# A change to a kernel

A Trainium2 kernel in raw Bass. Each change is traced through the code before it is run; then its result is given, and at the end why.

## The inputs

From the reference program:

~~~python
D_MODEL = 2048
BATCH = 1
SEQ = 256
DEPTH = 1
HEAD_DIM = 128
N_SB_HEADS = 8
N_NSA_HEADS = 8
N_NSA_KV = 2
NSA_GROUP = N_NSA_HEADS // N_NSA_KV
SB_WIDTH = N_SB_HEADS * HEAD_DIM
NSA_WIDTH = N_NSA_HEADS * HEAD_DIM
KV_WIDTH = N_NSA_KV * HEAD_DIM
MIX_WIDTH = SB_WIDTH + NSA_WIDTH
N_GATES = 3 * N_NSA_HEADS
IN_SPLITS = (SB_WIDTH, SB_WIDTH, SB_WIDTH, NSA_WIDTH, KV_WIDTH, KV_WIDTH, KV_WIDTH, KV_WIDTH, KV_WIDTH, KV_WIDTH, N_GATES)
IN_COLS = sum(IN_SPLITS)
Q_BLOCK = 128
CMP_BLOCK = 32
CMP_STRIDE = 16
CMP_HIDDEN = 256
SEL_BLOCK = 64
N_SELECT = 16
SEL_Q_CHUNK = 32
WINDOW = 512
N_BUCKETS = 32
MAX_DISTANCE = 128
PEER_HEADS = 8
PEER_N_KEYS = 128
PEER_N_EXPERTS = PEER_N_KEYS * PEER_N_KEYS
PEER_D_KEY = 256
PEER_TOPK = 16
PEER_TOKEN_CHUNK = 128
EPS = 1e-6
NEG = -1e30
BIG = 1e30
kernel_name = 'hybrid_sb_nsa_peer_layer'
_drawn_inputs = setup_inputs
def setup_inputs(seed: int = 0) -> dict:
    key = jax.random.key(seed)
    ks = jax.random.split(key, 19)
    f32 = jnp.float32
    L = DEPTH
    def nrm(k, shape, scale):
        return jax.random.normal(k, shape, f32) * scale
    def gain(k, shape):
        return 1.0 + 0.02 * jax.random.normal(k, shape, f32)
    return {
        'x': nrm(ks[0], (BATCH, SEQ, D_MODEL), 1.0),
        'norm1_g': gain(ks[1], (L, D_MODEL)),
        'w_in': nrm(ks[2], (L, D_MODEL, IN_COLS), D_MODEL ** -0.5),
        'cmp_pe': nrm(ks[3], (L, CMP_BLOCK, HEAD_DIM), 0.2),
        'cmp_k_w1': nrm(ks[4], (L, CMP_BLOCK * HEAD_DIM, CMP_HIDDEN), (CMP_BLOCK * HEAD_DIM) ** -0.5),
        'cmp_k_w2': nrm(ks[5], (L, CMP_HIDDEN, HEAD_DIM), CMP_HIDDEN ** -0.5),
        'cmp_v_w1': nrm(ks[6], (L, CMP_BLOCK * HEAD_DIM, CMP_HIDDEN), (CMP_BLOCK * HEAD_DIM) ** -0.5),
        'cmp_v_w2': nrm(ks[7], (L, CMP_HIDDEN, HEAD_DIM), CMP_HIDDEN ** -0.5),
        'q_norm_g': gain(ks[8], (L, HEAD_DIM)),
        'k_norm_g': gain(ks[9], (L, HEAD_DIM)),
        'rel_bias_table': nrm(ks[10], (N_BUCKETS, N_NSA_HEADS), 0.5),
        'sb_out_g': gain(ks[11], (L, SB_WIDTH)),
        'nsa_out_g': gain(ks[12], (L, NSA_WIDTH)),
        'w_out': nrm(ks[13], (L, MIX_WIDTH, D_MODEL), MIX_WIDTH ** -0.5),
        'norm2_g': gain(ks[14], (L, D_MODEL)),
        'peer_w_query': nrm(ks[15], (L, D_MODEL, PEER_HEADS * PEER_D_KEY), D_MODEL ** -0.5),
        'peer_sub_keys': nrm(ks[16], (L, PEER_HEADS, 2, PEER_N_KEYS, PEER_D_KEY // 2), (PEER_D_KEY // 2) ** -0.5),
        'peer_expert_u': nrm(ks[17], (L, PEER_N_EXPERTS, D_MODEL), D_MODEL ** -0.5),
        'peer_expert_v': nrm(ks[18], (L, PEER_N_EXPERTS, D_MODEL), 0.5),
    }
def setup_inputs(seed=0):
    import zlib
    import numpy as np
    out = dict(_drawn_inputs(seed))
    spreads = {}
    factors = {'q_norm_g': 3.388,
     'k_norm_g': 3.317,
     'sb_out_g': 28.928,
     'nsa_out_g': 29.453,
     'norm2_g': 16.037}
    for name, (base, spread) in spreads.items():
        noise = np.random.default_rng([zlib.crc32(name.encode()), seed]).standard_normal(out[name].shape)
        drawn = base * np.exp(spread * noise) if base else spread * noise
        out[name] = jnp.asarray(drawn.astype(out[name].dtype))
    for name, factor in factors.items():
        out[name] = (out[name] * factor).astype(out[name].dtype)
    return out
~~~

## The kernel

This version passes the check below. Parts that the changes do not touch are left out, as marked.

~~~python
from contextlib import ExitStack
import numpy as np
import concourse.bass as bass
from concourse import mybir
ALU = mybir.AluOpType
ACT = mybir.ActivationFunctionType
F32 = mybir.dt.float32
F32R = mybir.dt.float32r
U32 = mybir.dt.uint32
AX_X = mybir.AxisListType.X
P = 128
T = 256
D = 2048
TT = T // P
KC = D // P
HD = 128
NH = 8
NG = 2
GROUP = NH // NG
IN_COLS = 5656
EPS = 1e-6
NEG = -1e30
SCALE = HD ** -0.5
CMP_BLOCK, CMP_STRIDE, CMP_HIDDEN = 32, 16, 256
NC = (T - CMP_BLOCK) // CMP_STRIDE + 1
N_BUCKETS, MAX_DISTANCE = 32, 128
# ... lines 27 to 31 left out
COL_KCMP, COL_VCMP, COL_KSLC, COL_VSLC, COL_KWIN, COL_VWIN, COL_GATE = 4096, 4352, 4608, 4864, 5120, 5376, 5632
N_GATES = IN_COLS - COL_GATE
G_NORM1, G_NORM2, G_MIX, G_Q, G_K, G_PE = 0, 16, 32, 48, 49, 50
G_ALL = G_PE + CMP_BLOCK
RAW = 4
SPLIT = 2
STEP = 1024
CHUNK = 512
W_IN_CHUNKS = COL_GATE // CHUNK
STEPS_PER_CHUNK = D * CHUNK // P // STEP
# ... lines 42 to 50 left out
SP_IN = 0
# ... lines 52 to 56 left out
BIAS_W = 512
# ... lines 58 to 88 left out
def layer(nc, x, norm1_g, w_in, cmp_pe, cmp_k_w1, cmp_k_w2, cmp_v_w1, cmp_v_w2, q_norm_g, k_norm_g,
          rel_bias_table, sb_out_g, nsa_out_g, w_out, norm2_g, peer_w_query, peer_sub_keys,
          peer_expert_u, peer_expert_v, onehot, out):
    with ExitStack() as ctx:
        at_sbuf = {}
        def sb(name, shape, dt=F32):
# ... lines 95 to 97 left out
        def sem(name):
            if name not in sems:
                sems[name] = ctx.enter_context(nc.semaphore(name))
            return sems[name]
        bias_dram = nc.dram_tensor("bias_dram", [NH, SHIFTS, BIAS_W + 1], F32, kind="Internal").ap()
        big = sb("big", [P, BIG])
# ... lines 104 to 108 left out
        ident = sb("ident", [P, P])
# ... lines 110 to 119 left out
        ps = ctx.enter_context(nc.psum_tensor("ps", [P, 8, 512], F32))
        psf = ps[:, :, :].rearrange("p b n -> p (b n)")
        at = [0]
        def tiny(n):
            at[0] += n
            assert at[0] <= 320
            return small[:, at[0] - n:at[0]]
# ... lines 127 to 132 stand in the diff
        row_max = tiny(16)
        row_sum = tiny(16)
        coef = tiny(16)
        round_max = tiny(8).rearrange("p (r n) -> p r n", r=2)
        round_neg = tiny(8).rearrange("p (r n) -> p r n", r=2)
        round_sum = tiny(16).rearrange("p (r n) -> p r n", r=4)
        round_coef = tiny(8).rearrange("p (r n) -> p r n", r=2)
        has_block = tiny(1)
        kssq = tiny(2)
        krstd = tiny(2)
        minus_half = tiny(24)
# ... lines 144 to 149 left out
        X = part(TT * D).rearrange("p (t d) -> p t d", t=TT)
        A_PROJ = TT * D
        PROJ = part(TT * IN_COLS).rearrange("p (t n) -> p t n", t=TT)
        MIX = part(TT * D).rearrange("p (t d) -> p t d", t=TT)
        A_XN = A_PROJ + TT * IN_COLS + TT * D
        XN = part(TT * D).rearrange("p (t d) -> p t d", t=TT)
# ... lines 156 to 166 left out
        KVC = part(2 * NG * T).rearrange("p (b g n) -> p b g n", b=2, g=NG)
        W2S = part(512).rearrange("p (w n) -> p w n", w=4)
        neg_tri, neg_ones, before = part(P), part(P), part(P)
# ... lines 170 to 172 left out
        gain_rows = MIX[:, 0, 1536:1536 + P]
# ... lines 174 to 178 left out
        GATES_T = big[0:N_GATES, A_XN + 1312:A_XN + 1568]
# ... lines 180 to 183 left out
        ROWB = MIX[0:NH, 0, 0:BIAS_W]
        TABLE = MIX[0:N_BUCKETS, 0, 1024:1024 + NH]
        ONEHOT = MIX[0:N_BUCKETS, 1, 0:BIAS_W]
# ... lines 187 to 206 left out
        x_rows = x.rearrange("b (t p) d -> p (b t) d", p=P)
        out_rows = out.rearrange("b (t p) d -> p (b t) d", p=P)
        win_k = w_in[0].rearrange("(k p) n -> p k n", p=P)
# ... lines 210 to 213 left out
        hi_done, split_done, split_free = sem("hi_done"), sem("split_done"), sem("split_free")
        acc_free = sem("acc_free")
        cmp_used = sem("cmp_used")
        out_stored = sem("out_stored")
        gathered = [sem(f"gathered{i}") for i in range(RING)]
        head_step, dotted, added, pe_added = sem("head_step"), sem("dotted"), sem("added"), sem("pe_added")
        def row_here(eng, g):
# ... lines 221 to 226 stand in the diff
        def turned(use):
            return ht2 if use == 2 else ht
        def score_at(head, s):
            o = head % 2 * 2 * NKEYS + s * NKEYS
# ... lines 231 to 243 left out
        def _(sp):
            def load(slot, src, shape=None):
                dst = raw[:, slot, :]
                if shape:
                    dst = dst[:, 0:shape[0] * shape[1]].rearrange("p (a b) -> p a b", a=shape[0])
                sp.dma_start(dst, src).then_inc(raw_loaded[slot], 16)
            def chunk(src_k, c, signal, first):
                for s in range(STEPS_PER_CHUNK):
# ... lines 252 to 269 stand in the diff
                if s < RAW:
                    sp.wait_ge(split_done, SP_TAIL - RAW + s + 1)
                else:
                    sp.wait_ge(cmp_used, s - RAW + 1)
                w1 = (cmp_k_w1, cmp_v_w1)[s * 2 // CMP_STEPS][0].rearrange("(l p) n -> p l n", p=P)
                l = CMP_L * (s % (CMP_STEPS // 2))
                load(s % RAW, w1[:, l:l + CMP_L, :], (CMP_L, CMP_HIDDEN))
            for s in range(RAW):
                sp.wait_ge(cmp_used, CMP_STEPS - RAW + s + 1)
                load(s, wout_k[:, 2 * s:2 * s + 2, 0:CHUNK], (2, CHUNK))
            for s in range(RAW, STEPS_PER_CHUNK):
                sp.wait_ge(split_done, SP_OUT + s - RAW + 1)
                load(s % RAW, wout_k[:, 2 * s:2 * s + 2, 0:CHUNK], (2, CHUNK))
            sp.wait_ge(sem("nsa_out"), 1)
            sp.dma_start(SK, peer_sub_keys[0].rearrange("h s n d -> n (h s) d")).then_inc(sem("keys_loaded"), 16)
            sp.dma_start(gain_row2, norm2_g.broadcast_to([P, D])).then_inc(sem("gain_row_loaded"), 16)
            with sp.Fori(1, W_CHUNKS) as c:
                chunk(wout_k, c, split_done, c * STEPS_PER_CHUNK + SP_OUT - RAW)
            for n in range(STEPS_PER_CHUNK):
                h, q = divmod(n, HEAD_STEPS)
                sp.wait_ge(split_done, SP_QUERY + n - RAW + 1)
# ... lines 291 to 293 left out
            sp.wait_ge(sem("out_ready"), 1)
            sp.wait_ge(added, PICKS // 2)
            sp.dma_start(out_rows[:, 0, :], X[:, 0, :]).then_inc(out_stored, 16)
            sp.wait_ge(added, PICKS)
            sp.dma_start(out_rows[:, 1, V_PE:D], X[:, 1, V_PE:D]).then_inc(out_stored, 16)
            sp.wait_ge(sem("out_ready"), 2)
            sp.dma_start(out_rows[:, 1, 0:V_PE], X[:, 1, 0:V_PE]).then_inc(out_stored, 16)
            sp.wait_ge(out_stored, 16 * 3)
        @block.gpsimd
        def _(pool):
            made = sem("constants")
            pool.memset(ident[:], 0.0).then_inc(made, 1)
# ... lines 306 to 312 left out
            pool.affine_select(out=ident[:], in_=ident[:], compare_op=ALU.not_equal, fill=1.0, base=0,
# ... lines 314 to 316 left out
            pool.affine_select(out=before, in_=before, compare_op=ALU.is_gt, fill=0.0, base=0,
                               pattern=[[1, P]], channel_multiplier=-1).then_inc(made, 1)
            pool.affine_select(out=has_block, in_=has_block, compare_op=ALU.is_ge, fill=0.0, base=1 - CMP_BLOCK,
                               pattern=[[0, 1]], channel_multiplier=1).then_inc(made, 1)
# ... lines 321 to 329 stand in the diff
            for b in range(P // SHIFTS):
                pool.wait_ge(split_done, SP_IN + BIAS_AFTER + BIAS_APART * b)
# ... lines 332 to 337 stand in the diff
                pool.memset(PROJ[:, v, 0:CMP_BLOCK * 64], 0.0).then_inc(sem("blocks_cleared"), 1)
            power(3, nrstd[:, TT * NH:24])
            power(4, rstd[:, 0:TT])
            power(5, krstd[0:NC])
            power(6, rstd[:, TT:2 * TT])
            power(7, rstd[:, 0:TT])
# ... lines 344 to 350 left out
            for m in range(STEPS):
                if m < PICKS:
# ... lines 353 to 356 left out
                    pool.indirect_dma_start(ring[g % RING], None, u_table,
                                            bass.IndirectOffsetOnAxis(pick_row[:, m:m + 1], 0)).then_inc(gathered[g % RING], 16)
                if m >= LAG:
                    g = v_place(m - LAG)
                    ring_free(g)
                    pool.indirect_dma_start(ring[g % RING], None, v_table,
                                            bass.IndirectOffsetOnAxis(pick_row[:, m - LAG:m - LAG + 1], 0)).then_inc(gathered[g % RING], 16)
        @block.scalar
        def _(act):
            act_step = sem("act_step")
            steps = [0]
            def link(ins):
                steps[0] += 1
                ins.then_inc(act_step, 1)
                act.wait_ge(act_step, steps[0])
            def loaded_at(slot, uses):
                act.wait_ge(raw_loaded[slot], 16 * uses)
            def hi_steps(uses0, n0, a, b):
                for s in range(a, b):
                    loaded_at(s % RAW, uses0 + (s // RAW + 1))
                    act.wait_ge(split_free, n0 + s + 1)
                    act.activation(split_hi[:, s % SPLIT, :], raw[:, s % RAW, :], ACT.Copy).then_inc(hi_done, 1)
            def hi_product(raw0, n0, chunks):
                with act.Fori(0, chunks) as c:
                    hi_steps(c * 2 + raw0 // RAW, c * STEPS_PER_CHUNK + n0, SPLIT, STEPS_PER_CHUNK + SPLIT)
            def turned_hi(use, gain0, k0=0, k1=KC):
                for k in range(k0, k1):
                    if k % 2 == 0:
                        act.wait_ge(sem("rows_turned"), (KC // 2) * use + k // 2 + 1)
                    o = turned_at(use, k)
                    act.activation(turned(use)[:, k, 0:T], psf[:, o:o + T], ACT.Copy,
                                   scale=gain_cols[:, gain0 + k:gain0 + k + 1]).then_inc(sem("ht_hi"), 1)
            def squares(src, dst):
                act.activation(XN[:, 1, 0:src.shape[1]], src, ACT.Square, accum_out=dst).then_inc(sem("act_squares"), 1)
# ... lines 391 to 403 stand in the diff
            turned_hi(0, G_NORM1, 8, KC)
            hi_product(RAW_IN, SP_IN, FIRST_BESIDE)
            act.preload_act_table_set("natural_log_exp_and_others")
            for n in range(BESIDE_STEPS):
                g = FIRST_BESIDE * STEPS_PER_CHUNK + n
                if n >= SPLIT:
                    loaded(act, g % RAW, RAW_IN + g)
                    act.wait_ge(split_free, SP_IN + g + 1)
                    act.activation(split_hi[:, g % SPLIT, :], raw[:, g % RAW, :], ACT.Copy).then_inc(hi_done, 1)
                b = n // 12
                if n % 12 == 1:
                    act.wait_ge(sem("sb_turned"), b + 1)
                    act.activation(QKT[:, :, 0:T], ps[:, 4:8, 0:T], ACT.Copy, scale=SCALE).then_inc(sem("sb_q"), 1)
# ... lines 417 to 419 left out
                if n % 12 == 4:
                    act.wait_ge(sem("sb_abs"), b + 1)
                    act.activation(T1f, T1f, ACT.Exp, scale=-1.0).then_inc(sem("sb_exp_abs"), 1)
# ... lines 423 to 425 left out
                if n % 12 == 9:
                    act.wait_ge(sem("sb_cumsum"), b + 1)
                    act.activation(T1, ps[:, 4:8, 0:384], ACT.Exp).then_inc(sem("sb_exp"), 1)
            act.wait_ge(sem("tail_loaded"), 16)
            for s in range(TAIL_STEPS):
# ... lines 431 to 437 stand in the diff
                               scale=gain_cols[:, G_Q:G_Q + 1]).then_inc(sem("q_ready"), 1)
            q_out(0)
            scale_rows(4, MIX, 0, D // 2, 1)
            turned_hi(1, G_MIX, 0, 4)
            q_out(1)
            turned_hi(1, G_MIX, 4, 8)
            def round_exp(r):
                act.wait_ge(sem("ns_shifted"), r + 1)
                for h in range(2):
                    for t in range(TT):
                        v = T1r[:, r % 2, h, t * P:(1 + 2 * t) * P]
                        n = 2 * h + t
                        act.activation(v, v, ACT.Exp, bias=round_neg[:, r % 2, n:n + 1],
                                       accum_out=round_sum[:, r % 4, n:n + 1]).then_inc(sem("ns_exp"), 1)
            def round_turned(r):
# ... lines 453 to 455 left out
                act.activation(T2r[:, r % 2].rearrange("p b n -> p (b n)"), psf[:, 4 * 512:4 * 512 + 6 * P], ACT.Copy).then_inc(sem("ns_pt"), 1)
            for r in range(ROUNDS + 1):
# ... lines 458 to 464 left out
                if r == 2:
                    act.wait_ge(sem("hidden_turned"), 1)
                    act.activation(HGT.rearrange("p w n -> p (w n)"), ps[:, 7, 0:256], ACT.Copy).then_inc(sem("hidden_t"), 1)
                if r == 7:
                    act.wait_ge(sem("cmp_shifted"), 1)
                    act.activation(cmp_p, cmp_p, ACT.Exp).then_inc(sem("cmp_exp"), 1)
                if r == 4:
                    hi_steps(RAW_OUT // RAW, SP_OUT, 0, SPLIT)
            act.wait_ge(sem("cmp_p_turned"), 1)
            act.activation(PCT[0:NC].rearrange("p b n -> p (b n)"), psf[0:NC, 0:2048], ACT.Copy).then_inc(sem("cmp_pt"), 1)
            hi_steps(RAW_OUT // RAW, SP_OUT, SPLIT, SPLIT + 1)
# ... lines 476 to 482 stand in the diff
            for c in range(1, W_CHUNKS):
                for n in range(STEPS_PER_CHUNK):
                    hi_steps(c * 2 + RAW_OUT // RAW, c * STEPS_PER_CHUNK + SP_OUT, n, n + 1)
                    if c < 3 and n == 3:
                        act.wait_ge(sem("keys_turned"), c)
                        b = 6 if c == 1 else 4
                        act.activation(SKT[:, (c - 1) * NH:c * NH, :].rearrange("p w n -> p (w n)"), psf[:, b * 512:(b + 2) * 512],
                                       ACT.Copy).then_inc(sem("keys_ready"), 1)
                    if n == 5:
                        turned_hi(2, G_NORM2, 4 * (c - 1), 4 * c)
            hi_steps(RAW_QUERY // RAW, SP_QUERY, 0, SPLIT)
            turned_hi(2, G_NORM2, 12, KC)
            hi_steps(RAW_QUERY // RAW, SP_QUERY, SPLIT, STEPS_PER_CHUNK)
            def query_out(c):
                act.wait_ge(split_free, SP_QUERY + (c + 1) * STEPS_PER_CHUNK + 2)
                act.activation(PQT[:, 4 * c:4 * c + 4, :].rearrange("p w n -> p (w n)"), psf[:, 4 * 512:6 * 512], ACT.Copy).then_inc(sem("pq_ready"), 1)
            def head_exp(n):
# ... lines 500 to 502 left out
                act.activation(v, v, ACT.Exp, scale=rstd[:, t:t + 1], accum_out=exp_sum[:, n:n + 1]).then_inc(sem("head_exp"), 1)
            def head_gelu(n):
                act.wait_ge(dotted, (n + 1) * TOPK)
                t = n // NH
                act.activation(pick_act[:, n * TOPK:(n + 1) * TOPK], pick_dot[:, n * TOPK:(n + 1) * TOPK],
                               ACT.Gelu_apprx_tanh, scale=rstd[:, t:t + 1]).then_inc(sem("head_acted"), 1)
            def pick_diag(m):
# ... lines 510 to 513 left out
                act.activation(diag[:, m % DIAGS, :], ident[:, :], ACT.Copy, scale=pick_w[:, m:m + 1]).then_inc(sem("diag_made"), 1)
            act.wait_ge(sem("inverse_rms"), 7)
# ... lines 516 to 530 left out
        def _(dve):
            dve_step = sem("dve_step")
            steps = [0]
            def link(ins):
                steps[0] += 1
                ins.then_inc(dve_step, 1)
                dve.wait_ge(dve_step, steps[0])
            def flag(name, n=1):
                dve.sem_inc(sem(name), n)
            def lo(slot, n, width=STEP):
                dve.wait_ge(hi_done, n + 1)
                dve.tensor_tensor(split_lo[:, slot % SPLIT, 0:width], raw[:, slot, 0:width],
                                  split_hi[:, slot % SPLIT, 0:width].bitcast(F32), ALU.subtract).then_inc(split_done, 1)
            norms = [0]
            def inverse_rms(dst, sums, n):
                norms[0] += 1
                dve.tensor_scalar(dst, sums, 1.0 / n, EPS, ALU.mult, ALU.add).then_inc(sem("mean_square"), 1)
                dve.wait_ge(sem("inverse_rms"), norms[0])
            def squares(src, dst, dump=None):
                if dump is None:
                    dump = XN[:, 0, 0:src.shape[1]]
                return dve.tensor_tensor_reduce(dump, src, src, 1.0, 0.0, ALU.mult, ALU.add, dst)
            def scale_rows(src, a=0, b=D, r=0):
                dve.tensor_scalar(XN[:, 0, a:b], src[:, 0, a:b], rstd[:, r:r + 1], None, ALU.mult).then_inc(sem("rows_normed"), 1)
            def turned_lo(use, gain0, k0=0, k1=KC):
                for k in range(k0, k1):
                    o = turned_at(use, k)
                    if k % 2 == 0:
                        dve.wait_ge(sem("ht_hi"), KC * use + k + 2)
                    dve.scalar_tensor_tensor(out=turned(use)[:, k, T:2 * T], in0=psf[:, o:o + T],
                                             scalar=gain_cols[:, gain0 + k:gain0 + k + 1],
                                             in1=turned(use)[:, k, 0:T].bitcast(F32), op0=ALU.mult,
                                             op1=ALU.subtract).then_inc(sem("ht_lo"), 1)
            def bank_pair(parity, width):
# ... lines 565 to 580 stand in the diff
            turned_lo(0, G_NORM1, 8, KC)
            def in_chunk(c, parity, prev):
                for s in range(0 if prev else SPLIT, STEPS_PER_CHUNK):
                    lo(s % RAW, c * STEPS_PER_CHUNK + s + SP_IN)
                    if s == 1 and prev:
                        to_proj(c - 1, 1 - parity, c * STEPS_PER_CHUNK + SP_IN)
            q_rows = PROJ[:, :, COL_Q:COL_Q + NH * HD]
            gate = gates.rearrange("p (t h r) -> p t h r", t=TT, r=3)
            def q_squares(t):
                return dve.tensor_tensor(SQ[:, t * 1024:(t + 1) * 1024], q_rows[:, t, :], q_rows[:, t, :], ALU.mult)
            def k_squares():
                for b, col in enumerate((COL_KSLC, COL_KWIN)):
                    k_rows = PROJ[:, :, col:col + NG * HD]
                    ins = dve.tensor_tensor(SQK[:, b * 512:(b + 1) * 512].rearrange("p (t n) -> p t n", t=TT), k_rows, k_rows, ALU.mult)
                link(ins)
            def nsa_scales(a, b):
                link(dve.tensor_reduce(nssq[:, a:b], big[:, A_QT + a * HD:A_QT + b * HD].rearrange("p (h d) -> p h d", d=HD), AX_X, ALU.add))
                norms[0] += 1
                dve.tensor_scalar(nrstd[:, a:b], nssq[:, a:b], 1.0 / HD, EPS, ALU.mult, ALU.add).then_inc(sem("mean_square"), 1)
# ... lines 600 to 602 left out
            def k_norm():
                dve.wait_ge(sem("inverse_rms"), norms[0])
# ... lines 605 to 610 left out
            def blocks():
                pe = gain_cols[:, G_PE:G_ALL].unsqueeze(2).broadcast_to([P, CMP_BLOCK, NC])
                dve.wait_ge(sem("blocks_cleared"), 2)
                for v in range(2):
                    for g in range(NG):
                        src = KVC[:, v, g, :]
                        windows = bass.AP(tensor=src.tensor, offset=src.offset, ap=[list(src.ap[0]), [1, CMP_BLOCK], [CMP_STRIDE, NC]])
                        dve.tensor_tensor(BLK[:, v, :, 32 * g:32 * g + NC], windows, pe, ALU.add).then_inc(sem("blocks_ready"), 1)
# ... lines 619 to 625 left out
            def sb_softplus(b):
                dve.wait_ge(sem("sb_ln"), b + 1)
                link(dve.scalar_tensor_tensor(out=T2, in0=ps[:, 4:8, 0:384], scalar=0.0, in1=T1, op0=ALU.max, op1=ALU.add))
                for v in diagonal(T2):
                    dve.tensor_tensor(v, v, mask4, ALU.mult).then_inc(sem("sb_softplus"), 1)
            def sb_weights(b):
                dve.wait_ge(sem("sb_exp"), b + 1)
                for v in diagonal(T1):
                    dve.scalar_tensor_tensor(out=v, in0=v, scalar=1.0, in1=mask4, op0=ALU.min, op1=ALU.mult).then_inc(sem("sb_a"), 1)
            def sb_out(b):
# ... lines 636 to 642 stand in the diff
                in_chunk(c + 1, 0, True)
            in_chunk(FIRST_BESIDE - 1, 1, True)
            dve.wait_ge(sem("constants"), 11)
            for n in range(BESIDE_STEPS):
                g = FIRST_BESIDE * STEPS_PER_CHUNK + n
                lo(g % RAW, SP_IN + g)
                if n % STEPS_PER_CHUNK == 1:
                    c = g // STEPS_PER_CHUNK
                    to_proj(c - 1, (c - 1) % 2, c * STEPS_PER_CHUNK + SP_IN)
# ... lines 652 to 661 left out
                if n == 3:
                    dve.wait_ge(acc_free, 2 + FIRST_BESIDE)
# ... lines 664 to 668 left out
                if n == 14:
                    dve.wait_ge(sem("inverse_rms"), norms[0])
# ... lines 671 to 673 left out
            dve.tensor_copy(KVC.rearrange("p b g n -> p (b g n)"), psf[:, 6 * 512:8 * 512]).then_inc(sem("kvc_ready"), 1)
            for s in range(TAIL_STEPS):
                dve.wait_ge(hi_done, SP_TAIL + s + 1)
                w = TAIL_K * N_GATES
                dve.tensor_tensor(split_lo[:, s, 0:w], tail_raw[:, s * w:(s + 1) * w],
                                  split_hi[:, s, 0:w].bitcast(F32), ALU.subtract).then_inc(split_done, 1)
            dve.wait_ge(sem("kvc_ready"), 1)
            blocks()
            to_proj(W_IN_CHUNKS - 1, (W_IN_CHUNKS - 1) % 2, SP_TAIL)
            dve.wait_ge(acc_free, 2 + W_IN_CHUNKS)
# ... lines 684 to 692 stand in the diff
                ins = squares(MIX[:, t, 0:1024], ssq[:, t:t + 1], XN[:, t, 0:1024])
# ... lines 694 to 701 stand in the diff
            dve.wait_ge(sem("inverse_rms"), norms[0])
            scale_rows(MIX, 0, D // 2, 0)
            turned_lo(1, G_MIX, 0, 8)
            def round_scores(r):
# ... lines 706 to 708 left out
                for h in range(2):
                    for t in range(TT):
                        a, w = t * P, (1 + t) * P
                        b0 = P * (TT - 1 - t)
                        ins = dve.tensor_tensor_reduce(T1r[:, r % 2, h, a:a + w], ps[:, 2 * (r % 2) + h, a:a + w],
                                                       BIAS[:, 2 * (r % 4) + h, b0:b0 + w], 1.0, -3.0e38, ALU.add, ALU.max,
                                                       round_max[:, r % 2, 2 * h + t:2 * h + t + 1])
                link(ins)
                dve.tensor_scalar(round_neg[:, r % 2], round_max[:, r % 2], -1.0, None, ALU.mult).then_inc(sem("ns_shifted"), 1)
# ... lines 718 to 732 left out
            dve.wait_ge(sem("nsa_cleared"), 1)
# ... lines 734 to 737 left out
            for r in range(2, ROUNDS + 2):
                if r < ROUNDS:
                    round_scores(r)
                if r == 5:
                    dve.wait_ge(sem("inverse_rms"), norms[0])
                    dve.tensor_tensor(KCV[0:NC, 0], KCV[0:NC, 0], krstd[0:NC].unsqueeze(2).broadcast_to([NC, NG, HD]), ALU.mult).then_inc(sem("kc_ready"), 1)
                round_out(r - 2)
                if r == 4:
# ... lines 746 to 750 left out
                    dve.tensor_scalar(krstd[0:NC], kssq[0:NC], 1.0 / HD, EPS, ALU.mult, ALU.add).then_inc(sem("mean_square"), 1)
                if r == 6:
                    dve.wait_ge(sem("kc_turned"), 1)
                    dve.tensor_scalar(KCT.rearrange("p g n -> p (g n)"), ps[:, 7, 0:32], gain_cols[:, G_K:G_K + 1], SCALE, ALU.mult, ALU.mult).then_inc(sem("kct_ready"), 1)
# ... lines 755 to 764 left out
                if r == 8:
                    dve.wait_ge(sem("cmp_exp"), 1)
                    link(dve.tensor_reduce(row_sum, cpr, AX_X, ALU.add))
                    link(dve.reciprocal(row_sum, row_sum))
                    rs = row_sum.rearrange("p (h t) -> p h t", t=TT)
                    cf = coef.rearrange("p (h t) -> p h t", t=TT)
                    link(dve.tensor_tensor(cf, rs, gate[:, :, :, 0].rearrange("p t h -> p h t"), ALU.mult))
                    link(dve.tensor_scalar(cf[:, :, 0], cf[:, :, 0], has_block, None, ALU.mult))
            for n in range(SPLIT):
                lo(n, SP_OUT + n)
            dve.wait_ge(sem("cmp_pv"), 1)
            for n in range(16):
                v = MIX[:, n % TT, 1024 + n // TT * HD:1024 + (n // TT + 1) * HD]
                ins = dve.scalar_tensor_tensor(out=v, in0=psf[:, 2048 + n * P:2048 + (n + 1) * P],
                                               scalar=coef[:, n:n + 1], in1=v, op0=ALU.mult, op1=ALU.add)
# ... lines 780 to 786 stand in the diff
            dve.wait_ge(sem("inverse_rms"), norms[0])
            scale_rows(MIX, D // 2, D, 2)
            lo(SPLIT + 1, SP_OUT + SPLIT + 1)
            turned_lo(1, G_MIX, KC // 2, KC)
            def to_x1(c):
                dve.wait_ge(split_free, SP_OUT + (c + 1) * STEPS_PER_CHUNK + 2)
                v = X[:, :, c * CHUNK:(c + 1) * CHUNK]
                dve.tensor_tensor(v, v, bank_pair((CH_OUT + c) % 2, CHUNK), ALU.add).then_inc(sem("x1_ready"), 1)
                dve.wait_ge(sem("x1_ready"), c + 1)
                dve.sem_inc(acc_free, 1)
# ... lines 797 to 802 left out
            def x1_gained(c):
                for t in range(TT):
                    v = slice(c * CHUNK, (c + 1) * CHUNK)
                    dve.tensor_tensor(XN[:, t, v], X[:, t, v], gain_row2[:, v], ALU.mult).then_inc(sem("rows_gained"), 1)
# ... lines 807 to 818 left out
            def query_sum(h, t):
# ... lines 820 to 824 left out
                dve.tensor_tensor(PQT[:, 2 * h:2 * h + 2, v], PQT[:, 2 * h:2 * h + 2, v], ps[:, 2 * h:2 * h + 2, v], ALU.add).then_inc(sem("pq_summed"), 1)
# ... lines 826 to 836 left out
            dve.tensor_scalar(rstd[:, 0:TT], ssq[:, 0:TT], 1.0 / D, EPS, ALU.mult, ALU.add).then_inc(sem("mean_square"), 1)
# ... lines 838 to 900 left out
            def pick_dot_of(m):
                row = row_here(dve, u_place(m))
                dve.tensor_tensor_reduce(row, row, XN[:, m // (PICKS // TT), :], 1.0, 0.0, ALU.mult, ALU.add,
                                         pick_dot[:, m:m + 1]).then_inc(dotted, 1)
            def head_weights(n):
# ... lines 906 to 908 left out
                dve.scalar_tensor_tensor(out=pick_w[:, v], in0=pick_exp[:, v], scalar=exp_sum[:, n:n + 1], in1=pick_act[:, v],
                                         op0=ALU.mult, op1=ALU.mult).then_inc(sem("head_weighted"), 1)
            def pick_add(m):
                t = m // (PICKS // TT)
                row = row_here(dve, v_place(m))
# ... lines 914 to 918 left out
                dve.scalar_tensor_tensor(out=v, in0=row[:, V_PE:D], scalar=pick_w[:, m:m + 1], in1=v, op0=ALU.mult, op1=ALU.add).then_inc(added, 1)
            def tile_out(t):
                dve.wait_ge(pe_added, (t + 1) * PICKS // TT)
                v = X[:, t, 0:V_PE]
                dve.tensor_tensor(v, v, psf[:, t * V_PE:(t + 1) * V_PE], ALU.add).then_inc(sem("out_ready"), 1)
# ... lines 924 to 929 left out
            for m in range(STEPS):
# ... lines 931 to 941 left out
                if m >= LAG:
                    if (m - LAG) % TOPK == 0:
                        j = (m - LAG) // TOPK
                        dve.wait_ge(sem("head_exp"), j + 1)
                        dve.reciprocal(exp_sum[:, j:j + 1], exp_sum[:, j:j + 1]).then_inc(sem("exp_inverse"), 1)
# ... lines 947 to 952 left out
        def _(pe):
            def turn_rows(use, normed, k0=0, k1=KC):
                pe.wait_ge(sem("rows_normed"), normed)
                for k in range(k0, k1):
                    for t in range(TT):
                        o = turned_at(use, k) + t * P
                        ins = pe.transpose(psf[:, o:o + P], XN[:, t, k * P:(k + 1) * P], ident[:, :])
                    if k % 2:
                        ins.then_inc(sem("rows_turned"), 1)
            def gemm_step(acc, slot, ks, width, n):
                pe.wait_ge(split_done, n + 1)
# ... lines 964 to 973 left out
            def rows_turned_lo(use, s):
                pe.wait_ge(sem("ht_lo"), KC * use + max(2 * s + 2, 4))
            def gemm_chunk(ch, parity, n0, use):
                pe.wait_ge(acc_free, ch + 1)
# ... lines 978 to 1024 left out
            def turn_queries(b):
                for h in range(4):
                    ins = turn_head(h // 2, (h % 2) * T, COL_Q + (4 * b + h) * HD)
                ins.then_inc(sem("q_turned"), 1)
            pe.sem_inc(split_free, 2)
# ... lines 1030 to 1040 stand in the diff
                gemm_chunk(c + 1, 1, c * STEPS_PER_CHUNK + STEPS_PER_CHUNK + SP_IN, 0)
            for n in range(BESIDE_STEPS):
                g = FIRST_BESIDE * STEPS_PER_CHUNK + n
                c, s = g // STEPS_PER_CHUNK, g % STEPS_PER_CHUNK
                if s == 0:
                    pe.wait_ge(acc_free, c + 1)
                b = n // 12
# ... lines 1048 to 1053 stand in the diff
                if n % 12 == 8:
                    sb_cumsum(b)
                if n % 12 == 11:
                    sb_values(b)
                if n == BESIDE_STEPS - 1:
# ... lines 1059 to 1062 left out
                gemm_step([ps[:, 2 * (c % 2) + t, :] for t in range(TT)], s % SPLIT, (2 * s, 2 * s + 1), CHUNK,
                          SP_IN + g)
            pe.wait_ge(acc_free, CH_TAIL + 1)
            for s in range(TAIL_STEPS):
                pe.wait_ge(split_done, SP_TAIL + s + 1)
# ... lines 1068 to 1076 left out
            pe.wait_ge(acc_free, 2 + W_IN_CHUNKS)
            compress(0, 0, 4)
            pe.wait_ge(sem("gates_ready"), 1)
            for t in range(TT):
                ins = pe.transpose(ps[:, 2, T + t * N_GATES:T + (t + 1) * N_GATES], GATES_T[:, t * P:(t + 1) * P], ident[0:N_GATES, 0:N_GATES])
            ins.then_inc(sem("gates_turned"), 1)
# ... lines 1083 to 1085 left out
            pe.wait_ge(acc_free, 2 + CH_TAIL + 1)
            for b, col in enumerate((COL_KSLC, COL_KWIN)):
                for g in range(NG):
                    ins = turn_head(2 + b, g * T, col + g * HD)
# ... lines 1090 to 1101 stand in the diff
                for h in range(2):
                    hh = 2 * (r % 4) + h
                    bank = 2 * (r % 2) + h
                    pe.matmul(ps[:, bank, 0:P], QT[:, hh, 0:P], KT[:, r // 4, hh // GROUP, 0:P], start=True, stop=True)
                    ins = pe.matmul(ps[:, bank, P:3 * P], QT[:, hh, P:T], KT[:, r // 4, hh // GROUP, :], start=True, stop=True)
                ins.then_inc(sem("ns_s"), 1)
            def round_turn(r):
# ... lines 1109 to 1111 left out
                for j in range(6):
                    ins = pe.transpose(psf[:, 4 * 512 + j * P:4 * 512 + (j + 1) * P], T1r[:, r % 2, j // 3, (j % 3) * P:(j % 3 + 1) * P], ident[:, :])
# ... lines 1114 to 1158 left out
            pe.wait_ge(sem("ht_lo"), KC + 8)
# ... lines 1160 to 1166 left out
            for b in range(16):
                ins = pe.transpose(psf[0:NC, b * P:(b + 1) * P], cmp_p[:, b * NC:(b + 1) * NC], ident[:, :])
# ... lines 1169 to 1171 left out
            for b in range(16):
                ins = pe.matmul(psf[:, 2048 + b * P:2048 + (b + 1) * P], PCT[0:NC, b, :], KCV[0:NC, 1, b // TT // GROUP, :], start=True, stop=True)
            ins.then_inc(sem("cmp_pv"), 1)
            acc = [ps[:, 2 * (CH_OUT % 2) + t, :] for t in range(TT)]
# ... lines 1176 to 1182 stand in the diff
                b = 4 if half else 6
                for w in range(NH):
                    ins = pe.transpose(psf[:, b * 512 + w * P:b * 512 + (w + 1) * P], SK[:, half * NH + w, :], ident[:, :])
                ins.then_inc(sem("keys_turned"), 1)
            def turn_x1(c):
                pe.wait_ge(sem("x1_ready"), c + 1)
                for k in range(4 * c, 4 * c + 4):
                    for t in range(TT):
                        o = turned_at(2, k) + t * P
                        ins = pe.transpose(psf[:, o:o + P], X[:, t, k * P:(k + 1) * P], ident[:, :])
                    if k % 2:
                        ins.then_inc(sem("rows_turned"), 1)
            for c in range(1, W_CHUNKS):
                pe.wait_ge(acc_free, CH_OUT + c + 1)
                acc = [ps[:, 2 * ((CH_OUT + c) % 2) + t, :] for t in range(TT)]
                for n in range(STEPS_PER_CHUNK):
# ... lines 1199 to 1201 left out
                    if n == 2 and c == 2:
                        pe.wait_ge(sem("ht_lo"), 2 * KC + 4)
# ... lines 1204 to 1209 left out
            def first_queries(n):
                h, q = divmod(n, HEAD_STEPS)
                pe.wait_ge(split_done, SP_QUERY + n + 1)
# ... lines 1213 to 1225 left out
            def queries(c, n):
                pe.wait_ge(split_done, SP_QUERY + c * STEPS_PER_CHUNK + n + 1)
# ... lines 1228 to 1249 left out
            def pick_add(m):
                t, k = divmod(m, PICKS // TT)
                row = row_here(pe, v_place(m))
# ... lines 1253 to 1258 left out
            pe.wait_ge(acc_free, CH_QUERY + 1)
            pe.wait_ge(sem("ht_lo"), 2 * KC + 8)
            for n in range(HEAD_STEPS - 1):
                pe.wait_ge(sem("ht_lo"), 2 * KC + HEAD_K * (n + 1))
# ... lines 1263 to 1265 left out
            pe.wait_ge(sem("ht_lo"), 3 * KC)
            pe.wait_ge(acc_free, CH_QUERY + 2)
# ... lines 1268 to 1304 left out
~~~

## The check

Each version is built for the chip and then run in the instruction-level simulator with its race detector on. The run must end, and the outputs must be finite and agree with the reference within bounds. A version can fail by a data race, a semaphore race, a deadlock, NaN or inf, wrong values, a read of memory that it has not written, or a refusal by the build. The simulator fills memory that was never written with NaN and refuses most reads of bytes that still belong to an earlier tile.

## Change 1, to the kernel above

~~~diff
--- before.py
+++ after.py
@@ -127,6 +127,8 @@
         ssq = tiny(8)
         x1_ssq = tiny(TT * W_CHUNKS)
         rstd = tiny(8)
+        x_rstd = tiny(2)
+        x_minus = tiny(2)
         gates = tiny(TT * N_GATES)
         nssq = tiny(24)
         nrstd = tiny(24)
@@ -221,6 +223,8 @@
             eng.wait_ge(gathered[g % RING], 16 * (g // RING + 1))
             return ring[g % RING]
         def turned_at(use, k):
+            if use == 0:
+                return (4, 6, 2, 4)[k // 4] * 512 + k % 4 * T
             if use == 2:
                 return (4 + 2 * (k // 4 % 2)) * 512 + k % 4 * T
             return (2 * KC // 4 + k % 4) * T if use == 1 and k < KC // 2 else k * T
@@ -252,18 +256,25 @@
                     if first is not None or s >= RAW:
                         sp.wait_ge(signal, (0 if first is None else first) + s - (RAW if first is None else 0) + 1)
                     load(s % RAW, src_k[:, 2 * s:2 * s + 2, bass.ds(c * CHUNK, CHUNK)], (2, CHUNK))
-            for t in range(TT):
-                sp.dma_start(X[:, t, :], x_rows[:, t, :]).then_inc(sem(f"x_loaded{t}"), 16)
-            for src, row, n in ((norm1_g[0], G_NORM1, 16), (norm2_g[0], G_NORM2, 16), (sb_out_g[0], G_MIX, 8),
-                                (nsa_out_g[0], G_MIX + 8, 8), (q_norm_g[0], G_Q, 1), (k_norm_g[0], G_K, 1)):
-                sp.dma_start(gain_rows[row:row + n, :], src.rearrange("(a n) -> a n", n=P)).then_inc(sem("gains_loaded"), 16)
-            sp.dma_start(gain_rows[G_PE:G_ALL, :], cmp_pe[0]).then_inc(sem("gains_loaded"), 16)
-            sp.dma_start(TABLE, rel_bias_table).then_inc(sem("table_loaded"), 16)
-            sp.dma_start(ONEHOT, onehot).then_inc(sem("table_loaded"), 16)
+            def load_x(q):
+                v = slice(q * CHUNK, (q + 1) * CHUNK)
+                sp.dma_start(X[:, :, v], x_rows[:, :, v]).then_inc(sem(f"x_loaded{q}"), 16)
+            def load_w(s):
+                load(s, win_k[:, 2 * s:2 * s + 2, 0:CHUNK], (2, CHUNK))
+            load_x(0)
+            load_w(0)
+            load_x(1)
+            load_x(2)
+            load_w(1)
+            load_x(3)
+            load_w(2)
+            load_w(3)
             sp.dma_start(W_TAIL, win_k[:, :, COL_GATE:IN_COLS]).then_inc(sem("tail_loaded"), 16)
             for v, w2 in enumerate((cmp_k_w2, cmp_v_w2)):
                 sp.dma_start(W2S[:, 2 * v:2 * v + 2, :], w2[0].rearrange("(f p) n -> p f n", p=P)).then_inc(sem("w2_loaded"), 16)
-            chunk(win_k, 0, split_done, None)
+            for s in range(RAW, STEPS_PER_CHUNK):
+                sp.wait_ge(split_done, SP_IN + s - RAW + 1)
+                load(s % RAW, win_k[:, 2 * s:2 * s + 2, 0:CHUNK], (2, CHUNK))
             with sp.Fori(1, W_IN_CHUNKS) as c:
                 chunk(win_k, c, split_done, c * STEPS_PER_CHUNK - RAW)
             for s in range(CMP_STEPS):
@@ -321,9 +332,7 @@
             def power(n, v):
                 pool.wait_ge(sem("mean_square"), n)
                 pool.tensor_tensor(v, v, minus_half[0:v.shape[0], 0:v.shape[1]], ALU.pow).then_inc(sem("inverse_rms"), 1)
-            power(1, rstd[:, 0:TT])
-            pool.wait_ge(sem("rows_turned"), 1)
-            pool.memset(MIX[:, :, 1024:2048], 0.0).then_inc(sem("nsa_cleared"), 1)
+            power(1, x_rstd)
             pool.wait_ge(sem("bias_rows"), 1)
             pool.dma_start(bias_dram[:, :, 0:BIAS_W], ROWB.unsqueeze(1).broadcast_to([NH, SHIFTS, BIAS_W])).then_inc(sem("bias_stored"), 16)
             pool.wait_ge(sem("bias_stored"), 16)
@@ -332,6 +341,7 @@
                 pool.dma_start(BIAS[b * SHIFTS:(b + 1) * SHIFTS],
                                bass.AP(tensor=bias_dram.tensor, offset=P - b * SHIFTS,
                                        ap=[[BIAS_W, SHIFTS], [SHIFTS * (BIAS_W + 1), NH], [1, 384]])).then_inc(sem("bias_loaded"), 16)
+            pool.memset(MIX[:, :, 1024:2048], 0.0).then_inc(sem("nsa_cleared"), 1)
             power(2, nrstd[:, 0:TT * NH])
             pool.wait_ge(sem("sb_turned"), 2)
             for v in range(2):
@@ -391,13 +401,14 @@
             def scale_rows(n, src, a=0, b=D, r=1):
                 act.wait_ge(sem("inverse_rms"), n)
                 act.activation(XN[:, 1, a:b], src[:, 1, a:b], ACT.Copy, scale=rstd[:, r:r + 1]).then_inc(sem("rows_normed"), 1)
-            act.wait_ge(sem("x_loaded1"), 16)
-            squares(X[:, 1, :], ssq[:, 1:2])
+            for src, row, n in ((norm1_g[0], G_NORM1, 16), (norm2_g[0], G_NORM2, 16), (sb_out_g[0], G_MIX, 8),
+                                (nsa_out_g[0], G_MIX + 8, 8), (q_norm_g[0], G_Q, 1), (k_norm_g[0], G_K, 1)):
+                act.dma_start(gain_rows[row:row + n, :], src.rearrange("(a n) -> a n", n=P)).then_inc(sem("gains_loaded"), 16)
+            act.dma_start(gain_rows[G_PE:G_ALL, :], cmp_pe[0]).then_inc(sem("gains_loaded"), 16)
+            act.dma_start(TABLE, rel_bias_table).then_inc(sem("table_loaded"), 16)
+            act.dma_start(ONEHOT, onehot).then_inc(sem("table_loaded"), 16)
             act.wait_ge(sem("gains_turned"), 1)
             link(act.activation(gain_cols[:], psf[:, 0:G_ALL], ACT.Copy))
-            act.sem_inc(sem("gains_ready"), 1)
-            act.wait_ge(sem("act_squares"), 1)
-            scale_rows(1, X)
             hi_steps(RAW_IN // RAW, SP_IN, 0, 1)
             turned_hi(0, G_NORM1, 0, 8)
             hi_steps(RAW_IN // RAW, SP_IN, 1, SPLIT)
@@ -431,7 +442,12 @@
                 act.wait_ge(split_free, SP_TAIL + s + 1)
                 act.activation(split_hi[:, s, 0:TAIL_K * N_GATES], tail_raw[:, s * TAIL_K * N_GATES:(s + 1) * TAIL_K * N_GATES], ACT.Copy).then_inc(hi_done, 1)
             act.wait_ge(split_free, SP_OUT + 2)
-            act.activation(GATES_T, ps[0:N_GATES, 2, 0:T], ACT.Exp, scale=-1.0).then_inc(sem("gate_exp"), 1)
+            act.activation(GATES_T, ps[0:N_GATES, 2, 0:T], ACT.Copy).then_inc(sem("gates_ready"), 1)
+            act.wait_ge(sem("gates_turned"), 1)
+            for t in range(TT):
+                v = slice(t * N_GATES, (t + 1) * N_GATES)
+                act.activation(gates[:, v], ps[:, 2, T + t * N_GATES:T + (t + 1) * N_GATES], ACT.Exp,
+                               scale=x_minus[:, t:t + 1]).then_inc(sem("gate_exp"), 1)
             def q_out(b):
                 act.wait_ge(sem("q_turned"), b + 1)
                 act.activation(QT.rearrange("p h n -> p (h n)")[:, b * 1024:(b + 1) * 1024], psf[:, 0:2 * 512], ACT.Copy,
@@ -476,7 +492,7 @@
             act.wait_ge(sem("nsa_out"), 1)
             squares(MIX[:, 1, 1024:2048], ssq[:, 3:4])
             hi_steps(RAW_OUT // RAW, SP_OUT, SPLIT + 1, SPLIT + 2)
-            act.wait_ge(sem("act_squares"), 2)
+            act.wait_ge(sem("act_squares"), 1)
             scale_rows(6, MIX, D // 2, D, 3)
             turned_hi(1, G_MIX, KC // 2, KC)
             hi_steps(RAW_OUT // RAW, SP_OUT, SPLIT + 2, STEPS_PER_CHUNK)
@@ -565,16 +581,11 @@
                 return ps[:, 2 * parity:2 * parity + 2, 0:width]
             def to_proj(c, parity, n_end):
                 dve.wait_ge(split_free, n_end + 2)
-                dve.tensor_copy(PROJ[:, :, bass.ds(c * CHUNK, CHUNK)], bank_pair(parity, CHUNK)).then_inc(acc_free, 1)
-            dve.wait_ge(sem("x_loaded0"), 16)
-            link(squares(X[:, 0, :], ssq[:, 0:1]))
-            dve.wait_ge(sem("act_squares"), 1)
-            inverse_rms(rstd[:, 0:TT], ssq[:, 0:TT], D)
-            scale_rows(X)
+                for t in range(TT):
+                    ins = dve.tensor_scalar(PROJ[:, t, bass.ds(c * CHUNK, CHUNK)], ps[:, 2 * parity + t, 0:CHUNK], x_rstd[:, t:t + 1],
+                                            None, ALU.mult)
+                ins.then_inc(acc_free, 1)
             dve.sem_inc(acc_free, 2)
-            dve.wait_ge(sem("bias_mm"), 1)
-            link(dve.tensor_copy(ROWB[:, 0:T + 1], ps[0:NH, 7, 0:T + 1]))
-            dve.memset(ROWB[:, T + 1:BIAS_W], NEG).then_inc(sem("bias_rows"), 1)
             lo(0, SP_IN)
             turned_lo(0, G_NORM1, 0, 8)
             lo(1, SP_IN + 1)
@@ -636,7 +647,20 @@
                 dve.wait_ge(sem("sb_pv"), b + 1)
                 dve.tensor_copy(MIX[:, :, b * 512:(b + 1) * 512].rearrange("p t (h d) -> p h t d", h=4),
                                 ps[:, 4:6, :].rearrange("p b (h t d) -> p (b h) t d", h=2, t=TT)).then_inc(sem("sb_out"), 1)
-            in_chunk(0, 0, False)
+            for s in range(SPLIT, STEPS_PER_CHUNK):
+                lo(s % RAW, SP_IN + s)
+                if s == 2:
+                    dve.wait_ge(sem("bias_mm"), 1)
+                    link(dve.tensor_copy(ROWB[:, 0:T + 1], ps[0:NH, 7, 0:T + 1]))
+                    dve.memset(ROWB[:, T + 1:BIAS_W], NEG).then_inc(sem("bias_rows"), 1)
+                if s in (3, 5):
+                    t = s // 2 - 1
+                    ins = squares(X[:, t, :], ssq[:, t:t + 1], XN[:, t, :])
+            link(ins)
+            norms[0] += 1
+            dve.tensor_scalar(x_rstd, ssq[:, 0:TT], 1.0 / D, EPS, ALU.mult, ALU.add).then_inc(sem("mean_square"), 1)
+            dve.wait_ge(sem("inverse_rms"), norms[0])
+            dve.tensor_scalar(x_minus, x_rstd, -1.0, None, ALU.mult).then_inc(sem("x_minus"), 1)
             with dve.Fori(0, FIRST_BESIDE // 2 - 1) as pair:
                 c = pair * 2 + 1
                 in_chunk(c, 1, True)
@@ -684,9 +708,6 @@
             k_squares()
             nsa_scales(TT * NH, 24)
             sb_out(1)
-            dve.wait_ge(sem("gate_exp"), 1)
-            link(dve.tensor_scalar(GATES_T, GATES_T, 1.0, None, ALU.add))
-            dve.reciprocal(GATES_T, GATES_T).then_inc(sem("gates_ready"), 1)
             k_norm()
             dve.wait_ge(sem("sb_out"), 2)
             for t in range(TT):
@@ -694,8 +715,9 @@
             link(ins)
             norms[0] += 1
             dve.tensor_scalar(rstd[:, 0:TT], ssq[:, 0:TT], 2.0 / D, EPS, ALU.mult, ALU.add).then_inc(sem("mean_square"), 1)
-            dve.wait_ge(sem("gates_turned"), 1)
-            dve.tensor_copy(gates, ps[:, 2, T:T + TT * N_GATES]).then_inc(acc_free, 1)
+            dve.wait_ge(sem("gate_exp"), TT)
+            link(dve.tensor_scalar(gates, gates, 1.0, None, ALU.add))
+            dve.reciprocal(gates, gates).then_inc(acc_free, 1)
             dve.wait_ge(acc_free, 2 + CH_TAIL + 1)
             dve.wait_ge(sem("k_turned"), 1)
             dve.tensor_scalar(KT.rearrange("p b g n -> p (b g n)"), psf[:, 2 * 512:4 * 512], gain_cols[:, G_K:G_K + 1], SCALE, ALU.mult, ALU.mult).then_inc(sem("k_ready"), 1)
@@ -780,7 +802,7 @@
             link(ins)
             flag("nsa_out")
             link(squares(MIX[:, 0, 1024:2048], ssq[:, 2:3]))
-            dve.wait_ge(sem("act_squares"), 2)
+            dve.wait_ge(sem("act_squares"), 1)
             norms[0] += 1
             dve.tensor_scalar(rstd[:, TT:2 * TT], ssq[:, TT:2 * TT], 2.0 / D, EPS, ALU.mult, ALU.add).then_inc(sem("mean_square"), 1)
             lo(SPLIT, SP_OUT + SPLIT)
@@ -1030,11 +1052,19 @@
             pe.wait_ge(sem("constants"), 11)
             pe.wait_ge(sem("gains_loaded"), 16 * 7)
             pe.transpose(psf[:, 0:G_ALL], gain_rows[0:G_ALL, :], ident[0:G_ALL, 0:G_ALL]).then_inc(sem("gains_turned"), 1)
+            for q in range(4):
+                pe.wait_ge(sem(f"x_loaded{q}"), 16)
+                if q == 3:
+                    pe.wait_ge(sem("ht_lo"), 4)
+                for k in range(4 * q, 4 * q + 4):
+                    for t in range(TT):
+                        o = turned_at(0, k) + t * P
+                        ins = pe.transpose(psf[:, o:o + P], X[:, t, k * P:(k + 1) * P], ident[:, :])
+                    if k % 2:
+                        ins.then_inc(sem("rows_turned"), 1)
+            pe.wait_ge(sem("ht_lo"), 8)
             pe.wait_ge(sem("table_loaded"), 32)
             pe.matmul(ps[0:NH, 7, :], TABLE, ONEHOT, start=True, stop=True).then_inc(sem("bias_mm"), 1)
-            pe.wait_ge(sem("gains_ready"), 1)
-            pe.wait_ge(sem("bias_rows"), 1)
-            turn_rows(0, 2)
             with pe.Fori(0, FIRST_BESIDE // 2) as pair:
                 c = pair * 2
                 gemm_chunk(c, 0, c * STEPS_PER_CHUNK + SP_IN, 0)
@@ -1048,6 +1078,8 @@
                 if n % 12 == 0:
                     if b:
                         pe.wait_ge(sem("sb_out"), b)
+                    else:
+                        pe.wait_ge(sem("bias_rows"), 1)
                     sb_turn(b)
                 if n % 12 == 2:
                     sb_scores(b)
@@ -1090,12 +1122,12 @@
             ins.then_inc(sem("k_turned"), 1)
             compress(0, 4, 8)
             pe.wait_ge(sem("sb_out"), 2)
-            turn_rows(1, 4, 0, 4)
+            turn_rows(1, 2, 0, 4)
             pe.wait_ge(sem("q_ready"), 1)
             turn_queries(1)
             compress(1, 0, 4)
             pe.wait_ge(sem("ht_lo"), KC + 4)
-            turn_rows(1, 4, 4, 8)
+            turn_rows(1, 2, 4, 8)
             def round_scores(r):
                 if r >= 2:
                     pe.wait_ge(sem("ns_shifted"), r - 1)
@@ -1176,7 +1208,7 @@
             for n in range(STEPS_PER_CHUNK):
                 if n == 3:
                     pe.wait_ge(sem("nsa_out"), 1)
-                    turn_rows(1, 6, KC // 2, KC)
+                    turn_rows(1, 4, KC // 2, KC)
                 pe.wait_ge(sem("ht_lo"), KC + 2 * n + 2)
                 gemm_step(acc, n % SPLIT, (2 * n, 2 * n + 1), CHUNK, SP_OUT + n)
             def turn_keys(half):
~~~

### Trace

1. Hunks in order:
 - `x_rstd`, `x_minus` from `small`, 4 columns.
 - `turned_at` for use 0: banks 4-5, 6-7, 2-3, 4-5.
 - SP: x in four column quarters, `x_loaded0..3`, interleaved with w_in; gain and table loads leave SP.
 - Pool: `power(1, x_rstd)`; MIX memset moves behind the BIAS loads, its `rows_turned` wait gone.
 - ACT: issues 9 DMAs; x squares, `gains_ready` and the first `scale_rows` go; gates become Copy, transpose, Exp; `act_squares` 2 becomes 1.
 - DVE: `to_proj` multiplies by `x_rstd`; bias rows and x squares move into chunk 0; gate arithmetic moves to `gates`; `act_squares` 2 becomes 1.
 - PE: transposes raw X, bias matmul after it, `bias_rows` wait before the first `sb_turn`, `rows_normed` 4, 4, 6 become 2, 2, 4.

2. Space. Visible `tiny` calls: 8+8+8+48+24+24 = 120, then 48, 40 and 29, giving 237; now 241 against 320. Lines 144 to 149 are left out, so the total may not be complete; growth is 16 bytes per partition.

3. Algebra. RMS scaling is per token, so x·gain·W can be scaled after the product. Token t·128+p is PSUM row p of accumulator t, and `x_rstd[:, t:t+1]` goes with `ps[:, 2 * parity + t, ...]`. The gate tail bypasses `to_proj`; it gets `scale=x_minus[:, t:t+1]` after its transpose, giving exp(-rstd·g), then +1 and reciprocal. Every product is scaled once.

4. Startup deadlock? PE turns gains after `gains_loaded` 112 (6+1 DMAs on ACT, so 7·16). It turns q=0,1,2 (8 transposes each, 2 increments), and q=3 waits `ht_lo` 4. DVE reaches `turned_lo(0, ..., 0, 8)` after `lo(0)`, which needs `hi_done` 1; ACT gives that after the gain copy with `raw_loaded[0]` 16 and `split_free` 1 (PE adds 2 up front). ACT's k=0..7 need `rows_turned` 1..4, all from q=0 and q=1. So `ht_lo` reaches 4 and then 8 without q=3. Then q=3 gives `rows_turned` 8, and k=8..15 follow. The chain is acyclic.

5. Do the new banks collide? Each bank holds two k of 256 columns: k=0,1 in bank 4; 2,3 in bank 5; 4,5 in bank 6; 6,7 in bank 7; 8..11 in 2,3; 12..15 in 4,5. The increment comes at odd k, after the bank's last write. DVE at even k waits `ht_hi` k+2, so ACT has left the bank; the Trainium skill's PSUM page makes even two readers a collision, and this wait keeps them apart. Rewriting 4,5 waits `ht_lo` 4, when k=0..3 are consumed. The bias matmul on bank 7 waits `ht_lo` 8. Chunk 1 writes banks 2,3 after chunk 0, whose step 7 requires max(16,4) = 16 through `rows_turned_lo`; its call sites lie in left-out lines, though its formula is per step.

6. Removed waits. `gains_ready`: bank 0 is rewritten by the first gemm after `split_done` 1, which follows `lo(0)`, `hi_done` 1, and ACT's linked gain copy. DVE reads `gain_cols` only after `ht_hi` 2, behind the same link. The early `dve.sem_inc(acc_free, 2)` frees nothing unsafe, since banks 0-3 are covered above.

7. Who tells DVE that X has landed? The squares run at s=3 and s=5 with t=0 and 1 (3//2-1, 5//2-1) and have no x wait. The preceding `turned_lo(0, G_NORM1, 8, KC)` ends on `ht_hi` 16, hence `rows_turned` 8, hence PE past `x_loaded3`. Both rows of every quarter are in. The dump overwrites XN, which PE no longer reads for use 0.

8. `link(ins)` targets the s=5 square, with `lo(6)` and `lo(7)` after it. The bias copy took step 1, this takes 2, and the wait is placed before `ssq` is read. VectorE is strict FIFO per the Trainium skill's TensorE page, so the t=0 square is ahead of it. `mean_square` 1 releases `power(1, x_rstd)`, DVE waits `inverse_rms` 1, and only then comes `in_chunk(1, ...)` with the first `to_proj`. Later norm counts 2, 3, 4 stay aligned.

9. Pool: `power(1)` precedes the `bias_rows` wait. `bias_rows` comes at s=2, `mean_square` after s=7; DVE does not wait on the bias store there. No cycle. The MIX memset covers `gain_rows` and TABLE; it follows `bias_rows`, which follows `bias_mm`, which follows PE's gain transpose. Its consumer waits `nsa_cleared`. ROWB lies in columns 0..511, untouched.

10. Bank 7 reused by `sb_turn(0)`: the new `pe.wait_ge(sem("bias_rows"), 1)` stands behind the linked copy of `ps[0:NH, 7, ...]`. The Fori gemms use banks 0-3 only.

11. Gates. ACT copies bank 2 to GATES_T and raises `gates_ready`; PE transposes to columns 256..303 of bank 2 and raises `gates_turned`; ACT's two Exps raise `gate_exp` to 2; DVE waits TT = 2, adds, links, and its reciprocal raises `acc_free`. PE's K transposes into banks 2,3 wait `acc_free` 2+CH_TAIL+1, so ACT has finished reading. Does ACT's new `gates_turned` wait lock? PE gets there through `acc_free` 2+W_IN_CHUNKS (from `to_proj`) and `gates_ready`, neither needing ACT's later work. GATES_T sits in XN columns 1312..1567; the square dump is 0..1023.

12. `x_minus` has its own semaphore that nobody waits on: an unordered ACT read? ACT reads it after `split_free` SP_OUT+2; PE's increments there follow `split_done` from DVE instructions queued long after `x_minus`, completing in FIFO order. The chain holds without the named wait.

13. Counts: `rows_normed` loses 2 and all three `turn_rows` drop by 2; `act_squares` loses 1 and both waits drop. SP's loads s=4..7 wait `split_done` 1..4, as `chunk` with `first=None` did. DMA on ACT is HWDGE, one of the two permitted issuers. `to_proj` has one PSUM tensor input and an SBUF pointer scalar, which is legal.

14. No fault survives. The riskiest new accesses are ACT's read of `x_minus`, ordered through `split_free`, and the reuse of banks 4-5, closed by `pe.wait_ge(sem("ht_lo"), 4)`. Remaining doubt is any unseen `tiny` calls and aliases. A pass is expected.

Verdict before the run: it passes the check (chance of passing: 85 in 100).

### Result

The version passed the check. It also gave the right result on a Trainium2 chip.

## Why change 1 passed

A near version failed with a data race:

~~~text
RaceCondition: Single-core race (core 0)
WRITE(big) without proper synchronization with prior op WRITE(big) which is DVE instruction #23, but this WRITE is only synchronized with DVE instructions through #22.
Prior Instruction I-4609 : DVE TENSOR_TENSOR_REDUCE out=[dt.float32@big_set+19504:[[32768, 128], [1, 2048]], dt.float32@small_set:[[320, 128], [1, 1]]] in=[dt.float32@big_set:[[32768, 128], [1, 2048]], dt.float32@big_set:[[32768, 128], [1, 2048]], 0, 1] isa_opcode=174 verify=True op_name=TENSOR_TENSOR_REDUCE rd1_en=True subdim=0 shape=CustomDveShape.TTSS imm2=0.0 row=1 perf_max=0 stateful=False 
[cut]
~~~

From that version to this one:

~~~diff
--- before.py
+++ after.py
@@ -656,5 +656,5 @@
                 if s in (3, 5):
                     t = s // 2 - 1
-                    ins = squares(X[:, t, :], ssq[:, t:t + 1])
+                    ins = squares(X[:, t, :], ssq[:, t:t + 1], XN[:, t, :])
             link(ins)
             norms[0] += 1
@@ -1123,10 +1123,10 @@
             compress(0, 4, 8)
             pe.wait_ge(sem("sb_out"), 2)
-            turn_rows(1, 4, 0, 4)
+            turn_rows(1, 2, 0, 4)
             pe.wait_ge(sem("q_ready"), 1)
             turn_queries(1)
             compress(1, 0, 4)
             pe.wait_ge(sem("ht_lo"), KC + 4)
-            turn_rows(1, 4, 4, 8)
+            turn_rows(1, 2, 4, 8)
             def round_scores(r):
                 if r >= 2:
@@ -1209,5 +1209,5 @@
                 if n == 3:
                     pe.wait_ge(sem("nsa_out"), 1)
-                    turn_rows(1, 6, KC // 2, KC)
+                    turn_rows(1, 4, KC // 2, KC)
                 pe.wait_ge(sem("ht_lo"), KC + 2 * n + 2)
                 gemm_step(acc, n % SPLIT, (2 * n, 2 * n + 1), CHUNK, SP_OUT + n)
~~~

The change runs two row sums of squares on VectorE inside chunk 0, at `if s in (3, 5):`, with one `link(ins)` after the loop. Each `tensor_tensor_reduce` also writes a 2048-wide dump, and nothing waits between the two squares for the first to complete. What keeps them apart is the explicit dump, `squares(X[:, t, :], ssq[:, t:t + 1], XN[:, t, :])`: row 0 for t=0, row 1 for t=1.

The near version left out that argument, so both took the default `XN[:, 0, 0:src.shape[1]]`. The message's prior op reads row 0 of `X` and writes 2048 columns at `big_set+19504`, which is `A_XN` = 4096 + 11312 + 4096, the start of `XN[:, 0, :]`. The second op is cut, but the repair identifies it as the s=5 square: the t=0 write stays where it was, and only the t=1 dump moves to another row. The other three edits only lower PE's `rows_normed` waits, which step 13 counts; a wait set too high can stall the kernel but cannot make this write race.

The stated reach, through #22, also fits. `lo(5)` waits for `hi_done`, which needs `split_free` 6, two of it given at the start. If each gemm step adds one (those lines are left out), that proves only `lo(3)`, the instruction just before the first square.

The deciding rule comes from the message: queue order on VectorE does not order two overlapping writes. The Vector page says this of a read after a write.

The `ssq` columns are distinct, and `link` waits for the second square before the sum is read.

The trace in hindsight. The forecast was right. Steps 7 and 8 came nearest: they recounted t=0 and t=1, the data's arrival, `link` and the norm counts correctly. Step 7 only said "The dump overwrites XN" and never asked whether the two squares share a row, so the risk the near run exposed was left unchecked; the FIFO argument of step 8 would not have caught it.

Step 2 allowed for unseen `tiny` calls and step 5 rested partly on unseen call sites of `rows_turned_lo`; the pass settles both for the simulator, along with the unwaited `x_minus` semaphore of step 12. The chip's right result supports the same kernel there.

To carry over. When one VectorE reduction becomes two with no completion wait between them, check the throwaway elementwise output as well as the reduced column: a default dump shared by both is a write-write race to the checker, whatever the queue order.
